# A change to a kernel

A Trainium2 kernel in raw Bass. Each change is traced through the code before it is run; then its result is given, and at the end why.

## The inputs

From the reference program:

~~~python
D_MODEL = 1024
BATCH = 1
SEQ = 512
DEPTH = 2
DEC_BATCH = 1
DEC_SEQ = 32
PAST_LEN = 256
CHUNK = 64
HEAD_DIM = 64
N_HEADS_A = 8
N_HEADS_B = 8
WIDTH_A = N_HEADS_A * HEAD_DIM
WIDTH_B = N_HEADS_B * HEAD_DIM
MIX_WIDTH = WIDTH_A + WIDTH_B
IDX_HEADS = 8
IDX_DIM = 64
TOPK_MAX = 256
Q_BLOCK = 128
N_BUCKETS = 32
T5_MAX_DISTANCE = 128
D_FF = 2816
CONV_WIDTH = 3
EPS = 1e-6
PROJ_SPLITS = (WIDTH_A, WIDTH_A, WIDTH_A, WIDTH_B, WIDTH_B, WIDTH_B, IDX_HEADS * IDX_DIM, IDX_DIM, IDX_HEADS)
PROJ_WIDTH = 3 * WIDTH_A + 3 * WIDTH_B + IDX_HEADS * IDX_DIM + IDX_DIM + IDX_HEADS
kernel_name = "hybrid_stickbreaking_dsa_convffn_step"
_drawn_inputs = setup_inputs
def setup_inputs(seed: int = 0) -> dict:
    key = jax.random.key(seed)
    ks = jax.random.split(key, 20)
    f32 = jnp.float32
    nrm = lambda k, shape, s=1.0: jax.random.normal(k, shape, f32) * s
    return {
        "x_prompt": nrm(ks[0], (BATCH, SEQ, D_MODEL)),
        "x_sample": nrm(ks[1], (DEC_BATCH, DEC_SEQ, D_MODEL)),
        "cache_a_k": nrm(ks[2], (DEPTH, DEC_BATCH, PAST_LEN, N_HEADS_A, HEAD_DIM)),
        "cache_a_v": nrm(ks[3], (DEPTH, DEC_BATCH, PAST_LEN, N_HEADS_A, HEAD_DIM)),
        "cache_b_k": nrm(ks[4], (DEPTH, DEC_BATCH, PAST_LEN, N_HEADS_B, HEAD_DIM)),
        "cache_b_v": nrm(ks[5], (DEPTH, DEC_BATCH, PAST_LEN, N_HEADS_B, HEAD_DIM)),
        "cache_idx_k": nrm(ks[6], (DEPTH, DEC_BATCH, PAST_LEN, IDX_DIM)),
        "state_ffn_conv": nrm(ks[7], (DEPTH, DEC_BATCH, CONV_WIDTH - 1, 2 * D_FF)),
        "rel_bias": nrm(ks[8], (N_BUCKETS, N_HEADS_B), 0.5),
        "norm1": 1.0 + nrm(ks[9], (DEPTH, D_MODEL), 0.01),
        "w_in": nrm(ks[10], (DEPTH, D_MODEL, PROJ_WIDTH), D_MODEL ** -0.5),
        "q_norm": 1.0 + nrm(ks[11], (DEPTH, HEAD_DIM), 0.01),
        "k_norm": 1.0 + nrm(ks[12], (DEPTH, HEAD_DIM), 0.01),
        "w_out": nrm(ks[13], (DEPTH, MIX_WIDTH, D_MODEL), MIX_WIDTH ** -0.5),
        "norm2": 1.0 + nrm(ks[14], (DEPTH, D_MODEL), 0.01),
        "w_up": nrm(ks[15], (DEPTH, D_MODEL, 2 * D_FF), D_MODEL ** -0.5),
        "conv_w": nrm(ks[16], (DEPTH, CONV_WIDTH, 2 * D_FF), CONV_WIDTH ** -0.5),
        "conv_b": nrm(ks[17], (DEPTH, 2 * D_FF), 0.01),
        "w_down": nrm(ks[18], (DEPTH, D_FF, D_MODEL), D_FF ** -0.5),
    }
def setup_inputs(seed=0):
    import zlib
    import numpy as np
    out = dict(_drawn_inputs(seed))
    spreads = {}
    factors = {'q_norm': 8.0, 'k_norm': 6.074, 'norm2': 3.924, 'conv_b': 4.445}
    for name, (base, spread) in spreads.items():
        noise = np.random.default_rng([zlib.crc32(name.encode()), seed]).standard_normal(out[name].shape)
        drawn = base * np.exp(spread * noise) if base else spread * noise
        out[name] = __import__('jax').numpy.asarray(drawn.astype(out[name].dtype))
    for name, factor in factors.items():
        out[name] = (out[name] * factor).astype(out[name].dtype)
    return out
~~~

## The kernel

This version passes the check below. Parts that the changes do not touch are left out, as marked.

~~~python
from contextlib import ExitStack
import math
import numpy as np
import concourse.bass as bass
from concourse import mybir
F32 = mybir.dt.float32
F32R = mybir.dt.float32r
BF16 = mybir.dt.bfloat16
ALU = mybir.AluOpType
ACT = mybir.ActivationFunctionType
P = 128
DM, SEQ, DEPTH, DEC, PAST = 1024, 512, 2, 32, 256
CHUNK, HD, NH, IDX_HEADS = 64, 64, 8, 8
DFF = 2816
EPS = 1e-6
N_BUCKETS, T5_MAX = 32, 128
TOK = SEQ + DEC
HALF = TOK // 2
KT = DM // P
PAIRS = NH // 2
QB = SEQ // P
KS = PAST + DEC
# ... lines 23 to 25 left out
FT = DFF // P
PARTS = [8, 8, FT - 16]
# ... lines 28 to 32 left out
LINE = 640
# ... lines 34 to 38 left out
def t5_bucket_of(rel):
    half, exact = N_BUCKETS // 2, N_BUCKETS // 4
# ... lines 41 to 58 left out
class Events:
    def __init__(self, sem, keys, by=1):
        self.sem = sem
        self.nth = {k: (i + 1) * by for i, k in enumerate(keys)}
        assert len(self.nth) == len(keys) and keys
        self.per_layer = len(keys) * by
    def at(self, layer, key, this_layer=True):
# ... lines 66 to 105 stand in the diff
    extra[n - 1] += [("G", "wo", 0, 0)]
    extra[n] += [("G", "wo", 1, 0)]
    s = []
    for i in range(n + 2):
        if i <= n:
            s += [("BL", i)]
        s += extra[i]
        if i >= 3 and B_TILES[i - 3][1] == QB - 1:
            s += [("BV", B_TILES[i - 3][0])]
        if i >= 2:
# ... lines 116 to 125 stand in the diff
    s += product("iq", 0) + [("E", "iq", 0), ("T", "ik", 0)]
    for p in range(1, PAIRS):
        s += product("iq", p) + [("IDX", p - 1), ("E", "iq", p)]
    pend = [("IDX", PAIRS - 1)]
# ... lines 130 to 155 stand in the diff
            s += product("ua", f + j)
            if f + j == 0:
                s += [("R", 2, KT - 2), ("R", 2, KT - 1), ("Y", "R", 2), ("M", "R", 2)]
            s += [("E", "ua", f + j)] + product("ug", f + j) + [("E", "ug", f + j), ("F", f + j)]
        for m in range(KT):
            s += product("wd", part * KT + m) + [("E", "wd", part * KT + m)]
# ... lines 162 to 167 stand in the diff
        if st[0] == "G" and st[3] == 1:
            assert units[n] == (st[1], st[2])
            if n + 2 < nu:
                out.append(("C", n + 2))
# ... lines 172 to 180 left out
def trunk(nc, io, out):
    units, steps = schedule()
# ... lines 183 to 190 left out
    with ctx:
        def sb(name, shape, dt=F32):
            return ctx.enter_context(nc.sbuf_tensor(name, shape, dt))
        def sem(name):
            return ctx.enter_context(nc.semaphore(name))
# ... lines 196 to 198 left out
        with ExitStack() as early:
            def eb(name, shape, dt=F32):
                return early.enter_context(nc.sbuf_tensor(name, shape, dt))
# ... lines 202 to 205 left out
        with ExitStack() as pro:
            x_nat = pro.enter_context(nc.sbuf_tensor("x_nat", [P, QB, DM], F32))
            xs_nat = pro.enter_context(nc.sbuf_tensor("xs_nat", [DEC, DM], F32))
# ... lines 209 to 215 left out
        q_pad = sb("q_pad", [P, 2, 2, TOK])
        k_t = sb("k_t", [P, 2, TOK])
        ik_t = sb("ik_t", [P, TOK])
        iks_t = sb("iks_t", [P, KS])
        q_smp = sb("q_smp", [P, PAIRS, 2, DEC])
# ... lines 221 to 232 left out
        rstd = sb("rstd", [P, TOK])
        va = sb("va", [P, TOK])
        vb = sb("vb", [P, TOK])
        sq = sb("sq", [P, 2, TOK])
        nraw = sb("nraw", [P, TOK])
# ... lines 238 to 253 left out
        a_ps = [ctx.enter_context(nc.psum_tensor(f"a_ps{i}", [P, 512], F32)) for i in range(4)]
# ... lines 255 to 257 left out
        def ev(name, keys, by=1):
            return Events(sem(name), keys, by)
# ... lines 260 to 262 left out
        g_full = ev("g_full", ends)
        g_free = [ev(f"g_free{i}", [u for n, u in enumerate(uses) if n % 2 == i]) for i in range(2)]
        par_in = ev("par_in", ["p"], 16 * 7)
        cache_in = {k: ev("cache_in_" + k, ["k"], 32 if k == "i" else 16) for k in "abi"}
        vcache_in = {k: ev("vcache_in_" + k, ["v"], 16) for k in "ab"}
        x_split = ev("x_split", [("X", i, j) for i in (1, 2) for j in range(KT)])
# ... lines 269 to 275 stand in the diff
        r_done = ev("r_done", norms)
        e_done = ev("e_done", [st for st in steps if st[0] == "E"])
        t_done = ev("t_done", [st for st in steps if st[0] == "T"])
        rows_out = ev("rows_out", [("ik",)] + [(n, p) for n in ("ak", "bk") for p in range(PAIRS)], 32)
# ... lines 280 to 299 left out
        o_full = ev("o_full", [("a", h) for h in heads] + [("a", "s")] + [("b", h) for h in heads] + [("b", "s")])
# ... lines 301 to 334 left out
        def halves(ap):
# ... lines 336 to 343 left out
        def unit_source(l, n):
            kind, i = units[n]
            if kind in ("wo",):
                src = io["w_out"][l][:, i * P:(i + 1) * P]
            elif kind == "ua":
                src = io["w_up"][l][:, i * P:(i + 1) * P]
            elif kind == "ug":
                src = io["w_up"][l][:, DFF + i * P:DFF + (i + 1) * P]
            elif kind == "wd":
                part, m = divmod(i, KT)
                r0 = sum(PARTS[:part]) * P
                src = io["w_down"][l][r0:r0 + PARTS[part] * P, m * P:(m + 1) * P]
            else:
                W = NH * HD
                at = {"aq": 0, "ak": W, "av": 2 * W, "bq": 3 * W, "bk": 4 * W, "bv": 5 * W, "iq": 6 * W, "ik": 7 * W}[kind]
                w = HD + IDX_HEADS if kind == "ik" else P
# ... lines 360 to 371 stand in the diff
        def w_view(t, c):
            off = [0, 512, 1024, 512 + COLS[1]][c]
            return t[:, off:off + COLS[c]]
# ... lines 375 to 378 left out
        def prob_f(j):
            return prob[:].rearrange("p a b -> p (a b)")[:, 0:TOK] if j % 2 == 0 else nraw[:]
        sq_keys = list(sq_done.nth)
# ... lines 382 to 389 stand in the diff
            eng.sem_inc(g_free[use_no[key] % 2].sem, 1)
        def g_free_now(eng, l, key):
            eng.wait_ge(g_free[use_no[key] % 2].sem, g_free[use_no[key] % 2].at(l, key))
# ... lines 393 to 408 left out
        def f_place(f):
            part = 0
# ... lines 411 to 414 left out
        def v_product(pe, l, w, h):
            p = h // 2
            if h == 0:
                pe.wait_ge(t_done.sem, t_done.at(l, ("T", w + "v", PAIRS - 1)))
# ... lines 419 to 423 left out
            mm.then_inc(o_full.sem, 1)
        def user_done(eng, l, kind, p, now=True):
# ... lines 426 to 442 left out
        def k_free(eng, l, kind, p):
            same, m = ring_before(k_use.index((kind, p)), len(k_use), 2)
            user_done(eng, l, *k_use[m], now=same)
# ... lines 446 to 463 left out
        def o_evac(dve, l, w, h):
            dve.wait_ge(o_full.sem, o_full.at(l, (w, h)))
            if (w, h) == ("a", 0):
                dve.wait_ge(g_full.sem, g_full.last(l, ("G", "wd", 3 * KT - 1)))
            t0 = 0 if w == "a" else PAIRS
            if h == "s":
                for e in range(2):
                    r = slice(e * HD, (e + 1) * HD)
                    src = a_ps[3][r, 0:PAIRS * 64].rearrange("p (t e q) -> p t e q", t=PAIRS, e=2)[:, :, e, :]
# ... lines 473 to 480 left out
        def _(sp):
# ... lines 482 to 494 left out
            for h in range(NH):
                src = bass.AP(t.tensor, h * LINE, [[1, P], [1, SEQ]])
                sp.dma_start(strip[:, h, :], src).then_inc(pro_line, 16)
                src = bass.AP(t.tensor, h * LINE + REL0 - PAST - (DEC - 1), [[1, DEC], [1, KS]])
                g, r = divmod(h, 4)
                sp.dma_start(bias_s[(3 - r) * DEC:(4 - r) * DEC, g, :], src).then_inc(pro_line, 16)
            with sp.Fori(0, DEPTH) as l:
                for st in steps:
# ... lines 503 to 511 left out
                        sp.wait_ge(g_full.sem, g_full.last(l, ("G", "wd", 3 * KT - 1)))
# ... lines 513 to 521 left out
                    elif k in ("kc", "kci"):
# ... lines 523 to 530 left out
                        if w == "i":
                            src = io["cache_idx_k"][l][0].rearrange("(t p) d -> p t d", p=P)
                            for e in range(2):
                                sp.dma_start(cache[:, :, e * HD:(e + 1) * HD], src).then_inc(cache_in["i"].sem, 16)
                        else:
                            src = io["cache_a_k" if w == "a" else "cache_b_k"][l][0].rearrange("(t p) h d -> p t (h d)", p=P)
# ... lines 537 to 539 left out
                            src = io["cache_a_v" if w == "a" else "cache_b_v"][l][0].rearrange("(t p) h d -> p t (h d)", p=P)
# ... lines 541 to 563 left out
                    elif k == "tail":
                        sp.wait_ge(tail_nat_done.sem, tail_nat_done.at(l, "t"))
                        sp.sem_inc(spacer, 1)
                        for j in range(4):
                            dst = out["p_conv" if j < 2 else "s_conv"][l][j % 2].rearrange("(f p) -> f p", p=P)
# ... lines 569 to 576 left out
        def _(act):
# ... lines 578 to 581 left out
            act.activation(prob[0:NH, :, :].rearrange("p a b -> p (a b)")[:, 0:LINE].rearrange("p (a b) -> p a b", a=2),
                           g_ps[0][0:NH, :, 0:LINE // 2], ACT.Copy).then_inc(pro_bias, 1)
            act.wait_ge(pro_set, 1)
            with act.Fori(0, DEPTH) as l:
                act.preload_act_table_set("natural_log_exp_and_others")
                for st in steps:
                    k = st[0]
                    if k == "C":
# ... lines 590 to 593 left out
                        act.wait_ge(g_full.sem, g_full.at(l, ("G", *units[m]), same))
                        act.activation(w_hi[:, n % SPLIT, 0:kt, 0:c], raw[:, n % RAW, 0:kt, 0:c], ACT.Copy).then_inc(hi_done.sem, 1)
                    elif k == "X":
# ... lines 597 to 599 left out
                        if which == 1:
                            act.wait_ge(x_new.sem, x_new.last(l, ("wd", 2 * KT + j)))
                        else:
                            act.wait_ge(x_new.sem, x_new.at(l, ("wo", j)))
                        if which == 1:
                            act.wait_ge(g_full.sem, g_full.last(l, ("G", "ug", FT - 1)))
                        else:
                            act.wait_ge(g_full.sem, g_full.at(l, ("G", "bk", PAIRS - 1)))
                        if j >= 2:
                            act.wait_ge(x_split.sem, x_split.at(l, ("X", which, j - 2)))
                        elif which == 2:
                            act.wait_ge(x_split.sem, x_split.at(l, ("X", 1, KT - 2 + j)))
                        else:
                            act.wait_ge(x_split.sem, x_split.last(l, ("X", 2, KT - 2 + j)))
                        act.activation(prob_f(j), x_t[:, j, :], ACT.Copy, scale=gains[:, which - 1, j:j + 1])
                        act.drain()
                        act.activation(h_hi[:, j, :], prob_f(j), ACT.Copy).then_inc(xg_done.sem, 1)
# ... lines 617 to 628 stand in the diff
                    elif k == "T":
                        kind, p = st[1], st[2]
                        act.wait_ge(g_full.sem, g_full.at(l, st))
                        g = gslot(st)
                        if kind in ("av", "bv"):
                            cols = slice(p * P, (p + 1) * P)
# ... lines 635 to 643 stand in the diff
                            ins = act.activation(vs_nat[kind[0]][0:DEC, 2, cols], g[0:DEC, 1, 0:P], ACT.Copy)
                            act.drain()
                            freed(act, st)
                            act.sem_inc(t_done.sem, 1)
                        else:
# ... lines 649 to 657 left out
                            act.drain()
                            freed(act, st)
                            act.sem_inc(t_done.sem, 1)
                    elif k == "IDX":
                        for e in range(2):
                            for b in range(1, IB):
# ... lines 664 to 668 left out
                                act.activation(prob[0:nq, i % 2, 0:w], a_ps[i % 4][0:nq, 0:w], ACT.Relu).then_inc(i_relu.sem, 1)
                    elif k == "AZ":
                        h = st[1]
                        for j, (o, w) in enumerate(ZB):
                            act.wait_ge(a_min.sem, a_min.at(l, (h, j)))
                            act.activation(work[:, o:o + w], work[:, o:o + w], ACT.Exp)
                            act.drain()
                            act.activation(work[:, o:o + w], work[:, o:o + w], ACT.Ln, bias=one_c[:, 0:1]).then_inc(a_ln.sem, 1)
                    elif k == "AW":
                        h = st[1]
                        act.wait_ge(as_full.sem, as_full.at(l, h))
                        act.wait_ge(o_full.sem, o_full.at(l, ("a", h - 1) if h else ("b", "s"), h > 0))
                        if h == 0:
                            act.wait_ge(a_prod.sem, a_prod.last(l, FT - 1))
# ... lines 683 to 694 stand in the diff
                        act.activation(wts[0:DEC, 512:768], a_ps[1][0:DEC, 0:256], ACT.Exp).then_inc(a_w.sem, 1)
                    elif k == "BX":
                        i = st[1]
# ... lines 698 to 702 left out
                    elif k == "BT":
                        t = btiles[st[1]]
                        act.wait_ge(bt_full.sem, bt_full.at(l, t))
                        if t[0] == "s":
                            act.activation(wts[:, t[1] * 384:t[1] * 384 + 256], a_ps[2][:, 0:256], ACT.Copy)
                            act.activation(wts[0:DEC, t[1] * 384 + 256:t[1] * 384 + 384], a_ps[2][0:DEC, 256:384], ACT.Copy).then_inc(bt_out.sem, 1)
                        else:
                            b = t[1]
                            n = min(b + 1, QB - 1)
                            dst = wts[:].rearrange("p (c q) -> p c q", q=P)[:, b:b + 3 * (n - 1) + 1:3, :]
# ... lines 713 to 716 left out
                    elif k == "O":
                        j = st[1]
                        act.wait_ge(o_out.sem, o_out.at(l, ("a" if j < PAIRS else "b", "s")))
# ... lines 720 to 724 left out
                    elif k == "E" and st[1] in ("ua", "ug"):
# ... lines 726 to 729 left out
                        else:
                            act.wait_ge(o_full.sem, o_full.at(l, ("b", "s")))
# ... lines 732 to 734 left out
                    elif k == "F":
                        f = st[1]
                        act.wait_ge(c_done.sem, c_done.at(l, ("ug", f)))
                        act.activation(cbuf["ug"], cbuf["ug"], ACT.Silu).then_inc(silu.sem, 1)
                        act.wait_ge(a_prod.sem, a_prod.at(l, f))
                        part, j = f_place(f)
                        if j == 0:
                            if part:
                                act.wait_ge(g_full.sem, g_full.at(l, ("G", "wd", part * KT - 1)))
                            else:
                                act.wait_ge(g_full.sem, g_full.at(l, ("G", "wo", KT - 1)))
# ... lines 746 to 757 left out
        def _(pe):
# ... lines 759 to 778 left out
            with pe.Fori(0, DEPTH) as l:
                for st in steps:
# ... lines 781 to 786 left out
                    if k == "G":
# ... lines 788 to 793 left out
                        for j in range(st[3] * kt // 2, (st[3] + 1) * kt // 2):
                            xh, xl = h_hi[:, j, :], h_lo[:, j, :]
                            if kind == "ik":
                                pe.wait_ge(x_split.sem, x_split.at(l, ("X", 1, j)))
                            if (kind, i) == ("ua", 0):
                                pe.wait_ge(x_split.sem, x_split.at(l, ("X", 2, j)))
                            if kind == "wd":
                                xh, xl = act_hi[:, j, :], act_lo[:, j, :]
                                if i % KT == 0:
                                    pe.wait_ge(a_lo.sem, a_lo.at(l, sum(PARTS[:i // KT]) + j))
# ... lines 804 to 814 left out
                        if st[3] == 1:
                            mm.then_inc(g_full.sem, 1)
                    elif k == "par":
# ... lines 818 to 820 left out
                        mm.then_inc(g_full.sem, 1)
                    elif k == "kc":
# ... lines 823 to 826 left out
                        mm.then_inc(g_full.sem, 1)
                    elif k == "kci":
# ... lines 829 to 831 left out
                        mm.then_inc(g_full.sem, 1)
                    elif k == "R":
                        _, which, j = st
                        if j == 0 and which == 1:
                            pe.wait_ge(v_done.sem, v_done.last(l, ("R", 2)))
                        if j == 0 and which == 2:
                            pe.wait_ge(b_exp.sem, b_exp.at(l, btiles[-1]))
                        pe.wait_ge(sq_done.sem, sq_done.at(l, st))
                        for a in range(2):
# ... lines 841 to 846 stand in the diff
                        mm.then_inc(g_full.sem, 1)
                    elif k == "T":
                        kind, p = st[1], st[2]
                        if kind == "bk":
                            pe.wait_ge(r_done.sem, r_done.at(l, ("bk", p)))
                            pe.sem_inc(spacer, 1)
                        else:
# ... lines 854 to 860 stand in the diff
                    elif k == "tail":
                        pe.wait_ge(e_done.sem, e_done.at(l, ("E", "ug", FT - 1)))
                        pe.sem_inc(spacer, 1)
                        for j in range(4):
                            mm = pe.transpose(g[0:UFT, 0, j * P:(j + 1) * P], tails[:, j, :], ident)
                        mm.then_inc(g_full.sem, 1)
                    elif k == "IDX":
                        p = st[1]
                        pe.wait_ge(e_done.sem, e_done.at(l, ("E", "iq", p)))
                        if p == 0:
# ... lines 871 to 873 left out
                            pe.wait_ge(v_done.sem, v_done.at(l, ("R", 1)))
                        for e in range(2):
                            for b in range(1, IB):
# ... lines 877 to 882 left out
                                pe.matmul(a_ps[i % 4][0:nq, 0:w], q_pad[:, q_slot("iq", p), e, q0:q0 + nq], keys, start=True, stop=True).then_inc(i_full.sem, 1)
                    elif k == "AZ":
                        h = st[1]
                        p, e = divmod(h, 2)
                        pe.wait_ge(e_done.sem, e_done.at(l, ("E", "ak", p)))
# ... lines 888 to 904 left out
                        mm.then_inc(as_full.sem, 1)
                    elif k == "AW":
# ... lines 907 to 918 stand in the diff
                                    pe.matmul(zs[kb][:, p * 64:(p + 1) * 64], ks_t["a"][:, p, kb * P:kb * P + w], q_smp[:, p, :, :],
                                              start=(p == 0 and kb != 1), stop=False, skip_group_check=True)
# ... lines 921 to 926 stand in the diff
                            pe.matmul(zs[0], neg_ones, sps[1], start=False, stop=False, skip_group_check=True)
                            pe.matmul(zs[0], neg_ones[0:DEC, :], sps[2], start=False, stop=False, skip_group_check=True)
                            pe.matmul(zs[1], neg_tri, sps[1], start=False, stop=False, skip_group_check=True)
                            pe.matmul(zs[1], neg_ones[0:DEC, :], sps[2], start=False, stop=True, skip_group_check=True)
                            pe.matmul(zs[2], neg_tri[0:DEC, 0:DEC], sps[2], start=False, stop=True, skip_group_check=True).then_inc(as_full.sem, 1)
                            pe.wait_ge(a_w.sem, a_w.at(l, "s"))
                            pe.wait_ge(o_out.sem, o_out.at(l, ("a", NH - 1)))
# ... lines 934 to 938 left out
                            mm.then_inc(o_full.sem, 1)
                    elif k == "BL" and st[1] < len(btiles):
# ... lines 941 to 958 left out
                        else:
                            p, e = divmod(h, 2)
                            if b == 0 and e == 0:
                                pe.wait_ge(r_done.sem, r_done.at(l, ("bk", p)))
# ... lines 963 to 1000 left out
        def _(dve):
# ... lines 1002 to 1022 left out
            with dve.Fori(0, DEPTH) as l:
                topk = topk_rounds(dve, l)
                for st in steps:
                    k = st[0]
                    if k == "par":
                        dve.wait_ge(g_full.sem, g_full.at(l, st))
# ... lines 1029 to 1031 left out
                        dve.drain()
                        freed(dve, st)
                    elif k == "kc":
                        dve.wait_ge(g_full.sem, g_full.at(l, st))
                        dve.wait_ge(o_full.sem, o_full.last(l, (st[1], "s")))
# ... lines 1037 to 1039 left out
                        dve.drain()
                        dve.sem_inc(kc_done.sem, 1)
                        freed(dve, st)
                    elif k == "kci":
                        dve.wait_ge(g_full.sem, g_full.at(l, st))
                        dve.wait_ge(i_full.sem, i_full.last(l, itiles[-1]))
                        dve.tensor_copy(iks_t[:, 0:PAST], gslot(st)[:, 0, 0:PAST])
                        dve.drain()
                        dve.sem_inc(kc_done.sem, 1)
                        freed(dve, st)
                    elif k == "N" or k == "R" and st[2] == KT - 1:
                        if k == "N":
                            dve.wait_ge(g_full.sem, g_full.at(l, st))
                            dve.tensor_scalar(halves(va[:]), gview(st), 1.0 / HD, EPS, ALU.mult, ALU.add)
                        else:
                            dve.wait_ge(r_full.sem, r_full.at(l, st))
                            for a in range(2):
                                dve.tensor_scalar(va[:, a * HALF:(a + 1) * HALF], a_ps[a][:, 0:HALF], 1.0 / DM, EPS, ALU.mult, ALU.add)
                        dve.drain()
                        dve.sem_inc(v_done.sem, 1)
                        if k == "N":
# ... lines 1061 to 1076 stand in the diff
                                q_free(dve, l, "bq", p)
                                for e in range(2):
# ... lines 1079 to 1089 stand in the diff
                                dve.drain()
                                dve.tensor_copy(ks_t["b"][:, p, PAST:KS], k_t[:, k_slot("bk", p), SEQ:TOK])
                        dve.drain()
                        dve.sem_inc(r_done.sem, 1)
                    elif k == "E":
                        kind, p = st[1], st[2]
                        dve.wait_ge(g_full.sem, g_full.at(l, ("G", kind, p)))
                        g = gview(("G", kind, p))
                        if kind in ("iq", "aq"):
# ... lines 1099 to 1102 left out
                            if kind == "aq":
                                dve.drain()
                                if p == 0:
                                    dve.wait_ge(o_full.sem, o_full.last(l, ("b", "s")))
                                for e in range(2):
# ... lines 1108 to 1116 stand in the diff
                                dve.wait_ge(i_full.sem, i_full.last(l, itiles[-1]))
                                dve.wait_ge(kc_done.sem, kc_done.at(l, "i"))
                                dve.tensor_copy(ik_t[0:HD, :], dst[0:HD, :])
                                dve.tensor_copy(iks_t[0:HD, PAST:KS], dst[0:HD, SEQ:TOK])
# ... lines 1121 to 1126 stand in the diff
                            dve.tensor_tensor(halves(x_t[:, m, :]), halves(x_t[:, m, :]), g, ALU.add)
                        else:
                            col = p if kind == "ua" else FT + p
                            u = ubuf[kind]
                            if p == 0:
                                dve.wait_ge(r_done.sem, r_done.at(l, ("R", 2)))
# ... lines 1133 to 1140 left out
                            dve.drain()
                            dve.tensor_copy(tails[:, 0:2, col:col + 1].rearrange("p a b -> p (a b)"), u[:, SEQ:SEQ + 2])
                            dve.tensor_copy(tails[:, 2:4, col:col + 1].rearrange("p a b -> p (a b)"), u[:, U - 2:U])
                        dve.drain()
# ... lines 1145 to 1148 left out
                        if kind in ("ua", "ug"):
                            dve.wait_ge(c_tap.sem, c_tap.at(l, (kind, p)))
                            c = cbuf[kind]
                            for tap in (1, 0):
                                dve.scalar_tensor_tensor(c, u[:, tap:tap + U - 2], par[:, tap, col:col + 1], c, ALU.mult, ALU.add)
                                dve.drain()
                            dve.sem_inc(c_done.sem, 1)
                    elif k == "F":
                        f = st[1]
                        dve.wait_ge(silu.sem, silu.at(l, f))
                        dve.tensor_tensor(cbuf["ua"], cbuf["ua"], cbuf["ug"], ALU.mult)
                        dve.drain()
                        dve.sem_inc(a_prod.sem, 1)
                        part, j = f_place(f)
# ... lines 1163 to 1165 left out
                        dve.drain()
                        dve.sem_inc(a_lo.sem, 1)
                    elif k == "IDX":
                        for e in range(2):
                            for b in range(1, IB):
# ... lines 1171 to 1175 left out
                                if h == 0 and b == 1:
                                    dve.wait_ge(t_done.sem, t_done.at(l, ("T", "ik", 0)))
                                    dve.wait_ge(g_full.sem, g_full.last(l, ("G", "wd", 3 * KT - 1)))
                                dst = score_of(b)
# ... lines 1180 to 1183 left out
                                dve.drain()
# ... lines 1185 to 1189 left out
                    elif k == "AZ":
                        h = st[1]
                        dve.wait_ge(az_full.sem, az_full.at(l, h))
                        if h:
                            dve.wait_ge(as_full.sem, as_full.at(l, h - 1))
                        else:
# ... lines 1196 to 1205 stand in the diff
                        for j, (r, o, w, z) in enumerate(views):
                            dve.tensor_scalar(work[0:r, o:o + w], z[0:r, 0:w], ZCAP, None, ALU.min).then_inc(a_min.sem, 1)
# ... lines 1208 to 1213 stand in the diff
                    elif k == "BL":
                        i = st[1]
                        if i < len(btiles):
# ... lines 1217 to 1227 left out
                            dve.drain()
                            dve.tensor_scalar(stat[:, i % 4, 1:2], stat[:, i % 4, 0:1], -1.0, None, ALU.mult).then_inc(b_max.sem, 1)
# ... lines 1230 to 1239 left out
            for i in range(QB + 1):
                r = P if i < QB else DEC
                dve.wait_ge(y_full, i + 1)
                dst = x_nat[:, i, :] if i < QB else xs_nat[:]
                dve.tensor_copy(dst.rearrange("p (a c) -> p a c", a=2), g_ps[i % 2][0:r, :, :]).then_inc(y_nat, 1)
# ... lines 1245 to 1274 left out
def kernel(**inputs):
# ... lines 1276 to 1286 left out
    for name, a in data.items():
        arrays["in_" + name] = a
        io[name] = nc.dram_tensor("in_" + name, a.shape, mybir.dt.from_np(a.dtype), kind="ExternalInput").ap()
# ... lines 1290 to 1302 left out
~~~

## The check

Each version is built for the chip and then run in the instruction-level simulator with its race detector on. The run must end, and the outputs must be finite and agree with the reference within bounds. A version can fail by a data race, a semaphore race, a deadlock, NaN or inf, wrong values, a read of memory that it has not written, or a refusal by the build. The simulator fills memory that was never written with NaN and refuses most reads of bytes that still belong to an earlier tile.

## Change 1, to the kernel above

~~~diff
--- before.py
+++ after.py
@@ -66,40 +66,51 @@
         return layer * self.per_layer + (self.per_layer * this_layer + self.nth[key])
     def last(self, layer, key):
         return layer * self.per_layer + self.nth[key]
-def units_of_layer():
-    u = [("ik", 0)]
-    u += [("iq", p) for p in range(PAIRS)]
-    u += [("av", p) for p in range(PAIRS)]
-    for p in range(PAIRS):
-        u += [("aq", p), ("ak", p)]
-    u += [("bv", p) for p in range(PAIRS)]
-    for p in range(PAIRS):
-        u += [("bq", p), ("bk", p)]
-    u += [("wo", m) for m in range(KT)]
-    f = 0
-    for part, n in enumerate(PARTS):
-        for j in range(n):
-            u += [("ua", f + j), ("ug", f + j)]
-        u += [("wd", part * KT + m) for m in range(KT)]
-        f += n
-    return u
 def product(kind, i):
     return [("G", kind, i, 0), ("G", kind, i, 1)]
 B_TILES = [(h, b) for h in range(NH) for b in range(QB)] + [("s", 0), ("s", 1)]
+def a_phase():
+    fill = [("aq", 1), ("ak", 1), ("aq", 2), ("ak", 2), ("aq", 3), ("ak", 3), ("bv", 0), ("bv", 1), ("bq", 0)]
+    halves = [half for u in fill for half in product(*u)]
+    turn = [("T", "ak", 0)]
+    def take():
+        half = halves.pop(0)
+        if half[3] == 0:
+            return [half]
+        unit = half[1:3]
+        if unit[0] in ("ak", "bv"):
+            turn.append(("T", *unit))
+        return [half, ("E", *unit)]
+    def turned():
+        return [turn.pop(0)] if turn else []
+    s = []
+    for h in range(NH - 2):
+        s += [("AZ", h)] + take() + turned() + take() + [("AP", h), ("TOPK", 2), ("AS", h)]
+        s += take() + [("AW", h), ("TOPK", 2)] + turned()
+    assert not halves and not turn
+    bk, bv2, bv3 = product("bk", 0), product("bv", 2), product("bv", 3)
+    s += [("S", "bq", 0), ("AZ", 6), bk[0], ("N", "bq", 0), ("Y", "bq", 0), bk[1], ("AP", 6), ("TOPK", 2), ("AS", 6)]
+    s += [("M", "bq", 0), ("E", "bk", 0), ("S", "bk", 0), bv2[0], ("AW", 6), ("TOPK", 1), ("N", "bk", 0), ("Y", "bk", 0)]
+    s += [("AZ", 7), bv2[1], bv3[0], ("AP", 7), ("M", "bk", 0), ("E", "bv", 2), ("AS", 7), ("T", "bv", 2), ("T", "bk", 0)]
+    s += [("AW", 7), ("TOPK", 1), ("ASZ",), bv3[1], ("E", "bv", 3), ("TOPK", 2), ("ASS",), ("T", "bv", 3), ("TOPK", 99)]
+    return s
 def b_phase():
     extra = {i: [] for i in range(len(B_TILES) + 2)}
+    late = {i: [] for i in range(len(B_TILES) + 2)}
     for p in range(1, PAIRS):
         i = 8 * (p - 1)
         halves = product("bq", p)
         extra[i] += [halves[0]]
-        extra[i + 1] += [halves[1], ("E", "bq", p)]
-        extra[i + 2] += [("N", "bq", p)]
+        extra[i + 1] += [halves[1], ("E", "bq", p), ("S", "bq", p)]
+        late[i + 2] += [("N", "bq", p)]
         halves = product("bk", p)
-        extra[i + 3] += [("Y", "bq", p), halves[0]]
-        extra[i + 4] += [("M", "bq", p), halves[1], ("E", "bk", p)]
-        extra[i + 5] += [("N", "bk", p)]
-        extra[i + 6] += [("Y", "bk", p), ("M", "bk", p)]
-        extra[i + 7] += [("T", "bk", p)]
+        extra[i + 3] += [halves[0], ("Y", "bq", p)]
+        late[i + 3] += [("M", "bq", p)]
+        extra[i + 4] += [halves[1], ("E", "bk", p), ("S", "bk", p)]
+        late[i + 5] += [("N", "bk", p)]
+        extra[i + 6] += [("Y", "bk", p)]
+        late[i + 6] += [("M", "bk", p)]
+        late[i + 7] += [("T", "bk", p)]
     n = len(B_TILES)
     for j in range(KT // 2):
         extra[25 + j] += [("O", j)]
@@ -116,10 +127,10 @@
             s += [("BT", i - 2)]
         if i < n:
             s += [("BX", i)]
+        s += late[i]
     s += [("BV", "s")]
     return s
 def schedule():
-    units = units_of_layer()
     s = [("par",), ("kc", "a"), ("kc", "b"), ("kci",)]
     s += [("X", 1, j) for j in range(KT)]
     s += product("ik", 0) + [("R", 1, j) for j in range(KT)] + [("Y", "R", 1), ("M", "R", 1), ("E", "ik", 0)]
@@ -130,26 +141,14 @@
     for p in range(PAIRS):
         s += product("av", p) + pend + [("E", "av", p)]
         pend = [("T", "av", p)]
-    s += [("TOPK", 6)]
-    for p in range(PAIRS):
-        s += product("aq", p) + pend + [("E", "aq", p)]
-        if p:
-            s += [("AS", 2 * p - 2), ("AW", 2 * p - 2), ("AZ", 2 * p - 1)]
-        s += [("TOPK", 4)] + product("ak", p) + [("E", "ak", p)]
-        if p:
-            s += [("AS", 2 * p - 1), ("AW", 2 * p - 1)]
-        s += [("TOPK", 4), ("AZ", 2 * p), ("T", "ak", p)]
-        pend = []
-    s += product("bv", 0) + [("E", "bv", 0), ("AS", 6), ("AW", 6), ("AZ", 7), ("TOPK", 6)] + product("bv", 1)
-    s += [("AS", 7), ("AW", 7), ("T", "bv", 0), ("E", "bv", 1), ("ASMP",), ("TOPK", 6), ("T", "bv", 1)]
-    s += product("bv", 2) + [("E", "bv", 2), ("TOPK", 6)] + product("bv", 3) + [("T", "bv", 2), ("E", "bv", 3), ("TOPK", 6)]
-    s += product("bq", 0) + [("T", "bv", 3), ("E", "bq", 0), ("N", "bq", 0), ("Y", "bq", 0), ("TOPK", 4), ("M", "bq", 0)]
-    s += product("bk", 0) + [("E", "bk", 0), ("N", "bk", 0), ("Y", "bk", 0), ("M", "bk", 0), ("TOPK", 99), ("T", "bk", 0)]
+    s += product("aq", 0) + pend + [("E", "aq", 0), ("TOPK", 3)] + product("ak", 0) + [("E", "ak", 0), ("TOPK", 1)]
+    s += a_phase()
     s += b_phase()
     s += [("O", j) for j in range(KT // 2, KT)]
     s += [("G", "wo", 0, 1), ("E", "wo", 0), ("X", 2, 0), ("G", "wo", 1, 1), ("E", "wo", 1), ("X", 2, 1)]
     for m in range(2, KT):
-        s += product("wo", m) + [("R", 2, m - 2), ("E", "wo", m), ("X", 2, m)]
+        halves = product("wo", m)
+        s += [halves[0], ("R", 2, m - 2), halves[1], ("E", "wo", m), ("X", 2, m)]
     f = 0
     for part, n in enumerate(PARTS):
         for j in range(n):
@@ -162,6 +161,7 @@
         f += n
     s += [("tail",)]
     out, n = [("L", 0), ("L", 1), ("C", 0), ("L", 2), ("C", 1), ("L", 3)], 0
+    units = [st[1:3] for st in s if st[0] == "G" and st[3] == 1]
     nu = len(units)
     for st in s:
         out.append(st)
@@ -269,7 +269,7 @@
         x_new = ev("x_new", [("wo", m) for m in range(KT)] + [("wd", m) for m in range(3 * KT)])
         xg_done = ev("xg_done", [("X", i, j) for i in (1, 2) for j in range(KT)])
         norms = [("R", 1)] + [(k, 0) for k in ("bq", "bk")] + [(k, p) for p in range(1, PAIRS) for k in ("bq", "bk")] + [("R", 2)]
-        sq_done = ev("sq_done", [st for st in steps if st[0] in ("R", "N")])
+        sq_done = ev("sq_done", [st for st in steps if st[0] in ("R", "S")])
         r_full = ev("r_full", [("R", 1, j) for j in range(KT)] + [("R", 2, j) for j in range(KT)])
         v_done = ev("v_done", norms)
         y_done = ev("y_done", norms)
@@ -360,12 +360,15 @@
                 src = io["w_in"][l][:, at + i * P:at + i * P + w]
             return src.rearrange("(k p) c -> p k c", p=P)
         q_use = [("iq", p) for p in range(PAIRS)] + [("aq", p) for p in range(PAIRS)] + [("bq", p) for p in range(PAIRS)]
-        k_use = [("ik", 0)] + [("av", p) for p in range(PAIRS)] + [("ak", p) for p in range(PAIRS)] \
-            + [("bv", p) for p in range(PAIRS)] + [("bk", p) for p in range(PAIRS)]
+        k_use = [("ik", 0)] + [("ak", p) for p in range(PAIRS)] + [("bk", p) for p in range(PAIRS)]
         def q_slot(kind, p):
             return q_use.index((kind, p)) % 2
         def k_slot(kind, p):
             return k_use.index((kind, p)) % 2
+        def rows_source(kind, p):
+            if kind in ("av", "bv"):
+                return (nraw, vb)[p % 2][:]
+            return k_t[:, k_slot(kind, p), :]
         def z_view(c):
             bank, off = [(0, 0), (1, 0), (2, 0), (1, COLS[1])][c]
             return a_ps[bank][:, off:off + COLS[c]]
@@ -382,8 +385,10 @@
         def before_sq(act, l, key):
             i = sq_keys.index(key)
             prev = sq_keys[i - 2]
-            e = r_full if prev[0] == "R" else g_full
-            act.wait_ge(e.sem, e.at(l, prev, i >= 2))
+            if prev[0] == "R":
+                act.wait_ge(r_full.sem, r_full.at(l, prev, i >= 2))
+            else:
+                act.wait_ge(g_full.sem, g_full.at(l, ("N", *prev[1:]), i >= 2))
         def sq_slot(key):
             return sq[:, sq_keys.index(key) % 2, :]
         def freed(eng, key):
@@ -617,12 +622,14 @@
                     elif k == "R":
                         before_sq(act, l, st)
                         act.activation(sq_slot(st), x_t[:, st[2], :], ACT.Square).then_inc(sq_done.sem, 1)
-                    elif k == "N":
+                    elif k == "S":
                         act.wait_ge(e_done.sem, e_done.at(l, ("E", st[1], st[2])))
                         before_sq(act, l, st)
                         act.activation(sq_slot(st), nraw[:], ACT.Square).then_inc(sq_done.sem, 1)
                     elif k == "Y":
                         act.wait_ge(v_done.sem, v_done.at(l, st[1:]))
+                        if st[1] == "bq" and st[2] < 2:
+                            act.wait_ge(g_full.sem, g_full.at(l, ("T", "bv", (1, 3)[st[2]])))
                         act.activation(vb[:], va[:], ACT.Ln)
                         act.drain()
                         act.activation(vb[:], vb[:], ACT.Exp, scale=-0.5).then_inc(y_done.sem, 1)
@@ -635,9 +642,9 @@
                             if p == 0 and kind == "av":
                                 act.wait_ge(g_full.sem, g_full.last(l, ("G", "wd", 3 * KT - 1)))
                                 act.wait_ge(v_out.sem, v_out.last(l, "b"))
-                            if p == 0 and kind == "bv":
+                            if kind == "bv":
+                                act.wait_ge(o_full.sem, o_full.at(l, ("a", 2 * p + 1)))
                                 act.wait_ge(v_out.sem, v_out.at(l, "a"))
-                                act.wait_ge(o_full.sem, o_full.at(l, ("a", NH - 1)))
                             act.activation(v_nat[:, :, cols], g[:, 0, :].rearrange("p (t c) -> p t c", t=QB), ACT.Copy)
                             if p == 0:
                                 act.wait_ge(o_full.sem, o_full.last(l, (kind[0], "s")))
@@ -683,12 +690,13 @@
                         for j, (o, w) in enumerate(ZB):
                             ins = act.activation(wts[:, o:o + w], a_ps[j][:, 0:w], ACT.Exp)
                         ins.then_inc(a_w.sem, 1)
-                    elif k == "ASMP":
+                    elif k == "ASZ":
                         for j, (r, o, w) in enumerate(((P, 0, 512), (DEC, 512, 256))):
                             act.wait_ge(a_min.sem, a_min.at(l, ("s", j)))
                             act.activation(work[0:r, o:o + w], work[0:r, o:o + w], ACT.Exp)
                             act.drain()
                             act.activation(work[0:r, o:o + w], work[0:r, o:o + w], ACT.Ln, bias=one_c[0:r, 0:1]).then_inc(a_ln.sem, 1)
+                    elif k == "ASS":
                         act.wait_ge(as_full.sem, as_full.at(l, "s"))
                         act.wait_ge(o_full.sem, o_full.at(l, ("a", NH - 1)))
                         act.activation(wts[:, 0:512], a_ps[0][:, 0:512], ACT.Exp)
@@ -841,6 +849,7 @@
                             mm = pe.matmul(a_ps[a][:, 0:HALF], ones, sq_slot(st)[:, a * HALF:(a + 1) * HALF], start=(j == 0), stop=(j == KT - 1))
                         mm.then_inc(r_full.sem, 1)
                     elif k == "N":
+                        st = ("S", *st[1:])
                         pe.wait_ge(sq_done.sem, sq_done.at(l, st))
                         for a in range(2):
                             mm = pe.matmul(g[:, a, 0:HALF], head_ones, sq_slot(st)[:, a * HALF:(a + 1) * HALF], start=True, stop=True)
@@ -854,7 +863,7 @@
                             pe.wait_ge(e_done.sem, e_done.at(l, ("E", kind, p)))
                             pe.sem_inc(spacer, 1)
                         c = HD + IDX_HEADS if kind == "ik" else P
-                        src = k_t[0:c, k_slot(kind, p), :]
+                        src = rows_source(kind, p)[0:c]
                         for t in range(QB):
                             pe.transpose(g[:, 0, t * P:t * P + c], src[:, t * P:(t + 1) * P], ident[0:c, 0:c])
                         pe.transpose(g[0:DEC, 1, 0:c], src[:, SEQ:TOK], ident[0:c, 0:c]).then_inc(g_full.sem, 1)
@@ -907,12 +916,12 @@
                         h = st[1]
                         pe.wait_ge(a_w.sem, a_w.at(l, h))
                         v_product(pe, l, "a", h)
-                    elif k == "ASMP":
-                        if True:
+                    elif k in ("ASZ", "ASS"):
+                        zs = [a_ps[0][:, 0:256], a_ps[0][:, 256:512], a_ps[1][0:DEC, 0:256]]
+                        if k == "ASZ":
                             pe.wait_ge(a_w.sem, a_w.at(l, NH - 1))
                             pe.wait_ge(kc_done.sem, kc_done.at(l, "a"))
                             pe.wait_ge(vcache_in["a"].sem, vcache_in["a"].at(l, "v"))
-                            zs = [a_ps[0][:, 0:256], a_ps[0][:, 256:512], a_ps[1][0:DEC, 0:256]]
                             for kb in range(SKB):
                                 for p in range(PAIRS):
                                     w = P if kb < 2 else DEC
@@ -921,6 +930,7 @@
                             for h in range(NH):
                                 mm = pe.matmul(zs[2][:, h * DEC:(h + 1) * DEC], ident_b[0:DEC, 0:DEC], causal_b[0:DEC, 0:DEC], start=False, stop=False, skip_group_check=True)
                             mm.then_inc(az_full.sem, 1)
+                        else:
                             pe.wait_ge(a_sp.sem, a_sp.at(l, ("s", 1)))
                             sps = [work[:, 0:256], work[:, 256:512], work[0:DEC, 512:768]]
                             pe.matmul(zs[0], neg_tri, sps[0], start=False, stop=False, skip_group_check=True)
@@ -1061,16 +1071,14 @@
                             freed(dve, st)
                     elif k == "M":
                         dve.wait_ge(y_done.sem, y_done.at(l, st[1:]))
-                        dve.tensor_tensor(va[:], va[:], vb[:], ALU.mult)
+                        dve.scalar_tensor_tensor(va[:], va[:], -0.5, vb[:], ALU.mult, ALU.mult)
                         dve.drain()
                         dve.tensor_tensor(va[:], va[:], vb[:], ALU.mult)
                         dve.drain()
-                        dve.tensor_scalar(va[:], va[:], -0.5, 1.5, ALU.mult, ALU.add)
-                        dve.drain()
                         if st[1] == "R":
-                            dve.tensor_tensor(rstd[:], va[:], vb[:], ALU.mult)
-                        else:
-                            dve.tensor_tensor(vb[:], va[:], vb[:], ALU.mult)
+                            dve.scalar_tensor_tensor(rstd[:], va[:], 1.5, vb[:], ALU.add, ALU.mult)
+                        else:
+                            dve.scalar_tensor_tensor(vb[:], va[:], 1.5, vb[:], ALU.add, ALU.mult)
                             dve.drain()
                             kind, p = st[1], st[2]
                             if kind == "bq":
@@ -1079,11 +1087,12 @@
                                     r = slice(e * HD, (e + 1) * HD)
                                     dve.scalar_tensor_tensor(q_pad[r, q_slot("bq", p), e, :], nraw[r, :], qk_gain[r, 0:1], vb[r, :], ALU.mult, ALU.mult)
                                 dve.drain()
-                                if p == 0:
+                                if p == 1:
                                     dve.wait_ge(o_full.sem, o_full.at(l, ("a", "s")))
-                                for e in range(2):
-                                    r = slice(e * HD, (e + 1) * HD)
-                                    dve.tensor_copy(q_smp[r, p, e, :], q_pad[r, q_slot("bq", p), e, SEQ:TOK])
+                                for pair in (range(2) if p == 1 else [p] if p else []):
+                                    for e in range(2):
+                                        r = slice(e * HD, (e + 1) * HD)
+                                        dve.tensor_copy(q_smp[r, pair, e, :], q_pad[r, q_slot("bq", pair), e, SEQ:TOK])
                             else:
                                 k_free(dve, l, "bk", p)
                                 dve.scalar_tensor_tensor(k_t[:, k_slot("bk", p), :], nraw[:], qk_gain[:, 1:2], vb[:], ALU.mult, ALU.mult)
@@ -1108,9 +1117,18 @@
                                     r = slice(e * HD, (e + 1) * HD)
                                     dve.tensor_copy(q_smp[r, p, e, :], q_pad[r, q_slot(kind, p), e, SEQ:TOK])
                         elif kind in ("ik", "av", "bv", "ak"):
-                            k_free(dve, l, kind, p)
+                            if kind in ("ik", "ak"):
+                                k_free(dve, l, kind, p)
+                            elif (kind, p) == ("bv", 2):
+                                dve.wait_ge(sq_done.sem, sq_done.at(l, ("S", "bk", 0)))
+                            elif p >= 2:
+                                dve.wait_ge(g_full.sem, g_full.at(l, ("T", kind, p - 2)))
+                            elif kind == "av":
+                                dve.wait_ge(x_split.sem, x_split.at(l, ("X", 1, KT - 1)))
+                            else:
+                                dve.wait_ge(g_full.sem, g_full.at(l, ("T", "av", PAIRS - 2 + p)))
                             c = HD + IDX_HEADS if kind == "ik" else P
-                            dst = k_t[0:c, k_slot(kind, p), :]
+                            dst = rows_source(kind, p)[0:c]
                             dve.tensor_tensor(halves(dst), gview(("G", kind, p), c), halves(rstd[0:c, :]), ALU.mult)
                             dve.drain()
                             if kind == "ik":
@@ -1121,6 +1139,10 @@
                             if kind == "ak":
                                 dve.tensor_copy(ks_t["a"][:, p, PAST:KS], dst[:, SEQ:TOK])
                         elif kind in ("bq", "bk"):
+                            if kind == "bq" and p < 2:
+                                dve.wait_ge(g_full.sem, g_full.at(l, ("T", "bv", 2 * p)))
+                            else:
+                                dve.wait_ge(sq_done.sem, sq_done.at(l, sq_keys[sq_keys.index(("S", kind, p)) - 1]))
                             dve.tensor_tensor(halves(nraw[:]), g, halves(rstd[:]), ALU.mult)
                         elif kind in ("wo", "wd"):
                             m = p % KT
@@ -1196,10 +1218,12 @@
                             dve.wait_ge(c_done.sem, c_done.last(l, ("ug", FT - 1)))
                         for j, (o, w) in enumerate(ZB):
                             dve.tensor_scalar(work[:, o:o + w], a_ps[j][:, 0:w], ZCAP, None, ALU.min).then_inc(a_min.sem, 1)
+                    elif k == "AP":
+                        h = st[1]
                         for j, (o, w) in enumerate(ZB):
                             dve.wait_ge(a_ln.sem, a_ln.at(l, (h, j)))
                             dve.tensor_tensor(work[:, o:o + w], work[:, o:o + w], a_ps[j][:, 0:w], ALU.max).then_inc(a_sp.sem, 1)
-                    elif k == "ASMP":
+                    elif k == "ASZ":
                         dve.wait_ge(az_full.sem, az_full.at(l, "s"))
                         dve.wait_ge(as_full.sem, as_full.at(l, NH - 1))
                         views = ((P, 0, 512, a_ps[0]), (DEC, 512, 256, a_ps[1]))
@@ -1208,6 +1232,7 @@
                         for j, (r, o, w, z) in enumerate(views):
                             dve.wait_ge(a_ln.sem, a_ln.at(l, ("s", j)))
                             dve.tensor_tensor(work[0:r, o:o + w], work[0:r, o:o + w], z[0:r, 0:w], ALU.max).then_inc(a_sp.sem, 1)
+                    elif k == "ASS":
                         o_evac(dve, l, "a", "s")
                     elif k == "AW":
                         o_evac(dve, l, "a", st[1])
~~~

### Trace

1. Hunks in diff order.
 - `units_of_layer` is removed. `a_phase` is new, interleaving G halves, T, AZ/AP/AS/AW, N/Y/M and TOPK. `b_phase` gains `late` and S steps.
 - `schedule` calls `a_phase` and derives `units` from the steps. The wo loop puts R between halves.
 - `sq_done` is keyed on S instead of N.
 - `k_use` drops av and bv. `rows_source` puts those rows in `nraw` (even p) or `vb` (odd p).
 - `before_sq` maps an S key to g_full of N.
 - ACT: S replaces N. Y has an extra wait on T bv. T bv waits o_full per pair. ASMP is split into ASZ and ASS.
 - PE: N rewrites `st` to S. T reads `rows_source`. ASMP is split.
 - DVE: M is fused, and the q_smp copy of pair 0 moves to p == 1. E has new waits. AP is split from AZ.

2. `a_phase` counts. `fill` has 9 units, so 18 halves; six heads take three each, so the assert on `halves` holds.
 - h=0: aq1.0, T ak0, aq1.1 with E, ak1.0.
 - h=1: ak1.1 with E, T ak1, aq2.0, aq2.1 with E.
 - h=2: ak2.0, ak2.1 with E, aq3.0, T ak2.
 - h=3: aq3.1 with E, ak3.0, ak3.1 with E, T ak3.
 - h=4: bv0.0, bv0.1 with E, bv1.0, T bv0.
 - h=5: bv1.1 with E, T bv1, bq0.0, bq0.1 with E.
 `turn` is empty at the end, so both asserts pass. Each E ak p precedes AZ 2p: ak1 ends in h=1, ak2 in h=2, ak3 in h=3.

3. Is `nraw` safe with its new tenants? E av 0 waits `x_split ... ("X", 1, KT - 1)`, behind the last `prob_f` use of `nraw`. E av 2 waits T av 0, bv 0 waits T av 2, and bq 0 waits T bv 0. E bk 0 waits S bq 0's square, and M bq 0 precedes it on the same DVE stream. E bv 2 waits S bk 0 and sits after M bk 0. E bq 1 waits T bv 2. Every overwrite has its reader named.

4. Is `vb` safe? bv 1 waits T av 3. Y bq 0 waits T bv 1. E bv 3 follows M bk 0 on DVE. Y bq 1 waits T bv 3, through `(1, 3)[st[2]]`. Y bk 0 waits v_done of N bk 0, which DVE issues after M bq 0's final drain. Covered.

5. Is `sq` reuse right? S bk 0 takes the slot two keys back. For an R key the reader is r_full; for an S key it is g_full of N, whose matmul reads that slot. PE's renaming of `st` happens only within the N branch, and its printed wait uses the S key, which exists. Consistent.

6. The fused M: va·(-0.5)·vb, then ·vb, then (+1.5)·vb. That equals the old (1.5 − 0.5·va·vb²)·vb, with a drain between dependents. All operands are SBUF and share their partitions, so it is legal on VectorE.

7. `q_smp`: pair 0 is now copied at M bq 1, after o_full ("a","s"), from slot 0; bq 2 reuses slot 0 only later. In `v_nat`, T bv p waits o_full ("a", 2p+1) and v_out "a", so the overwritten columns have no pending reader. The exact waits in `user_done` are left out, so they are not judged.

8. The accumulator ring `g_ps`. `g_free` has two members, split by `n % 2` over `uses`, and `freed` increments `g_free[use_no[key] % 2]`. So uses alternate strictly over two slots, and a use may start only when the use two before it has been freed. A G use spans its two halves and is freed only by its E. How `uses` is filled is left out; both natural orders are tried below. Which steps consume a slot is visible: G, T and N, like par, kc, kci and tail, all write `g` and raise g_full.

9. Number the uses from bk0 by start, with n for bk0: bk0 n, N bq0 n+1, bv2 n+2, N bk0 n+3, bv3 n+4, T bv2 n+5, T bk0 n+6. The steps are:
 `("AZ", 7), bv2[1], bv3[0], ("AP", 7), ("M", "bk", 0), ("E", "bv", 2), ("AS", 7), ("T", "bv", 2), ("T", "bk", 0)`
 then
 `("AW", 7), ("TOPK", 1), ("ASZ",), bv3[1], ("E", "bv", 3)`.

10. Earlier interleavings first. aq1 open around T ak0, aq3 around T ak2, bv1 around T bv0, bk0 around N bq0 and bv2 around N bk0 each have one use inside the open product; that takes the other slot, already freed. bv2.0 needs bk0 freed: DVE's E bk 0 depends on bk0.1 and Y bq 0, both earlier. bv3.0 needs bv2 freed: E bv 2 waits for bv2.1, AP 7 and Y bk 0, none of which needs PE work after bv3.0. Those advance.

11. Does bv3 fit? Two uses, T bv2 and T bk0, lie between its halves. T bv2 (n+5) takes the slot of N bk0, freed by DVE's N, and is issued. T bk0 (n+6) takes the slot of n+4, which is bv3. Its free comes from E bv 3, which waits for g_full of ("G","bv",3), raised by `if st[3] == 1: mm.then_inc(g_full.sem, 1)` in bv3[1]. PE reaches bv3[1] only after T bk0, AW 7 and ASZ. PE thus waits on a free that needs its own later instruction.

12. Could `uses` follow ends instead? Then the order is T bv2, T bk0, bv3, and bv3 shares T bv2's slot and must wait for T bv2 to be freed. bv3[0] is issued before T bv2 on the same PE stream, so that is also a cycle. Only an order T bv2, bv3, T bk0 would fit two alternating slots, and it matches neither starts nor ends. If the wait were missing, T bk0 would overwrite bv3's half-finished sum; the passing design of `g_free` gives no sign of that.

13. Does another engine break the cycle? DVE after E bv 2 stops at o_evac of head 7, which needs AW 7 on PE. ACT evacuates T bv2 and then waits on g_full of T bk0. Neither can free bv3. The Trainium skill's hang page names this kind of cause: an unsatisfiable set of semaphore waits.

14. Remaining places. In `b_phase`, N bq is issued before bk.0, N bk after E bk, and T bk in late[i+7] before the next bq half; no product there encloses two uses. ASZ/ASS keep PE's z, az_full, a_sp and as_full order, with DVE and ACT split at the same points. No fault there.

15. Weighing: buffers and values trace clean, and the ring in steps 9 to 12 is certain on every schedule, already in layer 0. The forecast is that PE stalls at T bk 0 waiting for bv3's slot, and the run hangs. The remaining doubt is the unprinted construction of `uses`.

Verdict before the run: it deadlocks (chance of passing: 8 in 100).

### Result

The version deadlocked.

~~~text
DeadlockException: Deadlock detected!
simulate(): machine quiescent with 7 timeline(s) still parked — deadlock:
  Core 0: ACT waits for PE, PE waits for ACT.
  The program has branches, so an instruction said to be still to come may never run.
  Core 0: ACT is stuck at I-2146 (RegisterAlu, just before kernel.py:663): g_full (Sem104) is 175 and must be >= 176. PE I-3776 (Matmult, kernel.py:828) adds 1 on each pass of its loop, and PE is stuck in that loop at I-5642; 134 more instructions would add to it.
  Core 0: PE is stuck at I-5642 (RegisterAlu, just before kernel.py:868): g_free1 (Sem106) is 86 and must be >= 87. ACT I-1771 (Drain, just after kernel.py:664) adds 1 on each pass of its loop, and ACT is stuck in that loop at I-2146; 66 more instructions would add to it.
  Core 0: SP is stuck at I-523 (EventSemaphore, just before kernel.py:563): t_done (Sem122) is 29 and must be >= 30. ACT I-1473 (EventSemaphore, just before kernel.py:600) adds 1 on each pass of its loop, and ACT is stuck in that loop at I-2146; 16 more instructions would add to it.
  Core 0: DVE is stuck at I-11807 (TensorCopy, kernel.py:481): o_full (Sem137) is 25 and must be >= 26. PE I-4800 (Matmult, kernel.py:428) adds 1 on each pass of its loop, and PE is stuck in that loop at I-5642; 17 more instructions would add to it.
  Core 0: PL is stuck at I-14204 (TensorTensor, kernel.py:1282): hi_done (Sem102) is 129 and must be >= 130. ACT I-1320 (Activation, kernel.py:600) adds 1 on each pass of its loop, and ACT is stuck in that loop at I-2146; 104 more instructions would add to it.
~~~

## Trying a fix

Steps 9 to 11 already found this. PE waits at T bk 0 for `g_free1` 87: 67 uses per layer plus bv3, the twentieth on that slot. ACT waits for that transpose, `g_full` 176. The opening half of bv3 must follow T bk 0, leaving no use inside the product.

~~~diff
--- before.py
+++ after.py
@@ -92,6 +92,6 @@
     s += [("S", "bq", 0), ("AZ", 6), bk[0], ("N", "bq", 0), ("Y", "bq", 0), bk[1], ("AP", 6), ("TOPK", 2), ("AS", 6)]
     s += [("M", "bq", 0), ("E", "bk", 0), ("S", "bk", 0), bv2[0], ("AW", 6), ("TOPK", 1), ("N", "bk", 0), ("Y", "bk", 0)]
-    s += [("AZ", 7), bv2[1], bv3[0], ("AP", 7), ("M", "bk", 0), ("E", "bv", 2), ("AS", 7), ("T", "bv", 2), ("T", "bk", 0)]
-    s += [("AW", 7), ("TOPK", 1), ("ASZ",), bv3[1], ("E", "bv", 3), ("TOPK", 2), ("ASS",), ("T", "bv", 3), ("TOPK", 99)]
+    s += [("AZ", 7), bv2[1], ("AP", 7), ("M", "bk", 0), ("E", "bv", 2), ("AS", 7), ("T", "bv", 2), ("T", "bk", 0)]
+    s += [bv3[0], ("AW", 7), ("TOPK", 1), ("ASZ",), bv3[1], ("E", "bv", 3), ("TOPK", 2), ("ASS",), ("T", "bv", 3), ("TOPK", 99)]
     return s
 def b_phase():
~~~

T bv 2 now takes the slot that bv2 leaves, T bk 0 the slot of N bk 0, and bv3 the slot of T bv 2, which ACT frees without later PE work. The order of units and the count of 135 uses stay, so weight loading and later slots do not move. No other product encloses two uses. The remaining risk is a race or a wait in the left-out lines, such as `user_done`, that the stall hid. Chance of passing: 80 in 100.

The patched version passed the check.

The run confirms that with `bv3[0]` after T bk 0 the check ends and passes, on no chip. The patch cures the fault. It gives up issuing that half ahead of `("AP", 7)` and `("AS", 7)`; the rest of the interleaving stays. "must follow T bk 0" is too strong: `bv3[0]` between the two T steps, or T bk 0 after `bv3[1]`, also leaves at most one use inside. Neither was run.

## Why change 1 failed

The rule, from the code: on two alternating slots taken in order of start, a product open across two other uses blocks the second. Before the change, these halves came whole from `product("bv", 3)` and `product("bk", 0)`, with each T outside them. A chip would hang too (not run): the Trainium skill's page on debugging hangs lists unsatisfiable semaphore waits, and its TensorE page keeps matmuls in program order.

The trace in hindsight. The forecast was right, and by the real cause. Steps 9 and 11 decided it and hold, and step 13 placed the other engines correctly: DVE at head 7 and ACT at T bk 0.

Step 12 hedged over the left-out order of `uses`. The value 87 alone fits both orders, since in order of ends bv 3 would wait for T bv 2 as the twentieth odd use. The g_full value settles it as order of starts: 175 = 135+40 shows T bv 2 done, while in order of ends PE would have stopped at `bv3[0]`, before T bv 2. Step 15's layer 0 also holds, since `at` adds one `per_layer` even at layer 0. Step 8's strict alternation is true only within a layer: `n % 2` starts again in each layer and 135 is odd, so the last use of one layer and the first of the next are on the same slot. The cycle lies inside one layer, so this does not touch it. Steps 7 and 8 rested partly on left-out lines, as they said; the patched version passed with the buffers and waits that they traced, and no second fault showed.

To carry over. When a schedule splits products into halves over a two-slot ring, number the slot uses by start and check that no open product encloses two further uses on the same in-order engine.
